# A change to a kernel

A Trainium2 kernel in Tile for eight cores. Each change is traced through the code before it is run; then its result is given, and at the end why.

## The inputs

From the reference program:

~~~python
D_MODEL = 1024
BATCH = 1
SEQ = 512
DEPTH = 1
HEAD_DIM = 64
N_FOX_HEADS = 8
N_DIL_HEADS = 8
FOX_WIDTH = N_FOX_HEADS * HEAD_DIM
DIL_WIDTH = N_DIL_HEADS * HEAD_DIM
MIX_WIDTH = FOX_WIDTH + DIL_WIDTH
IN_WIDTH = 3 * FOX_WIDTH + N_FOX_HEADS + 3 * DIL_WIDTH
DILATION_PATTERNS = ((128, 1), (512, 4), (2048, 16))
Q_BLOCK = 128
RMS_EPS = 1e-6
NEG_INF = -1e30
PEER_HEADS = 8
PEER_NKEYS = 128
PEER_EXPERTS = PEER_NKEYS * PEER_NKEYS
PEER_TOPK = 16
PEER_QDIM = 256
PEER_HALF = PEER_QDIM // 2
PEER_CHUNK = 128
kernel_name = "hybrid_fox_dilated_peer_block"
_drawn_inputs = setup_float32
def setup_float32(seed: int = 0) -> dict:
    key = jax.random.key(0)
    ks = jax.random.split(key, 14)
    f32 = jnp.float32
    sd = D_MODEL ** -0.5
    x = jax.random.normal(ks[0], (BATCH, SEQ, D_MODEL), f32)
    norm1_g = 1.0 + 0.05 * jax.random.normal(ks[1], (DEPTH, D_MODEL), f32)
    w_in = jnp.concatenate([
        sd * jax.random.normal(ks[2], (DEPTH, D_MODEL, 3 * FOX_WIDTH), f32),
        0.1 * sd * jax.random.normal(ks[3], (DEPTH, D_MODEL, N_FOX_HEADS), f32),
        sd * jax.random.normal(ks[4], (DEPTH, D_MODEL, 3 * DIL_WIDTH), f32),
    ], axis=-1)
    b_forget = 3.0 + 0.1 * jax.random.normal(ks[5], (DEPTH, N_FOX_HEADS), f32)
    w_out = MIX_WIDTH ** -0.5 * jax.random.normal(ks[6], (DEPTH, MIX_WIDTH, D_MODEL), f32)
    norm2_g = 1.0 + 0.05 * jax.random.normal(ks[7], (DEPTH, D_MODEL), f32)
    peer_wq = sd * jax.random.normal(ks[8], (DEPTH, D_MODEL, PEER_HEADS * PEER_QDIM), f32)
    peer_subkeys = PEER_HALF ** -0.5 * jax.random.normal(ks[9], (DEPTH, PEER_HEADS, 2, PEER_NKEYS, PEER_HALF), f32)
    peer_u = sd * jax.random.normal(ks[10], (DEPTH, PEER_EXPERTS, D_MODEL), f32)
    peer_v = (PEER_HEADS ** -0.5) * jax.random.normal(ks[11], (DEPTH, PEER_EXPERTS, D_MODEL), f32)
    normf_g = 1.0 + 0.05 * jax.random.normal(ks[12], (D_MODEL,), f32)
    return {"x": x, "norm1_g": norm1_g, "w_in": w_in, "b_forget": b_forget, "w_out": w_out,
            "norm2_g": norm2_g, "peer_wq": peer_wq, "peer_subkeys": peer_subkeys,
            "peer_u": peer_u, "peer_v": peer_v, "normf_g": normf_g}
def setup_float32(seed=0):
    import zlib
    import numpy as np
    out = dict(_drawn_inputs(seed))
    spreads = {}
    factors = {'b_forget': 23.76}
    for name, (base, spread) in spreads.items():
        noise = np.random.default_rng([zlib.crc32(name.encode()), seed]).standard_normal(out[name].shape)
        drawn = base * np.exp(spread * noise) if base else spread * noise
        out[name] = __import__('jax').numpy.asarray(drawn.astype(out[name].dtype))
    for name, factor in factors.items():
        out[name] = (out[name] * factor).astype(out[name].dtype)
    return out
def setup_inputs():
    return {k: jnp.asarray(v).astype(jnp.bfloat16) for k, v in setup_float32(0).items()}
~~~

## The kernel

This version passes the check below.

~~~python
import numpy as np
import ml_dtypes
from concourse import bass, mybir
F32 = mybir.dt.float32
BF = mybir.dt.bfloat16
U32 = mybir.dt.uint32
ALU = mybir.AluOpType
ACTF = mybir.ActivationFunctionType
AX = mybir.AxisListType
GROUPS = [list(range(8))]
ALL = ("core_a", "core_b", "hbm")
EPS = 1e-6
BIG = 1e30
def input_shard_spec():
    return {
        "b_forget": (None, ALL),
        "peer_wq": (None, None, ALL),
        "peer_subkeys": (None, ALL, None, None, None),
        "peer_u": (None, ALL, None),
        "peer_v": (None, ALL, None),
    }
def _dil_tables():
    dist = 384 + np.arange(128)[:, None] - np.arange(512)[None, :]
    mult = ((dist <= 128).astype(np.int32) + (dist % 4 == 0) + (dist % 16 == 0)) * (dist >= 0)
    out = np.empty((8, 128, 512), np.float32)
    for h in range(8):
        bias = np.log(np.maximum(mult, 1)) - 2.0 ** (-(h + 1)) * dist
        out[h] = -np.where(mult > 0, bias, -BIG)
    return out.reshape(8 * 128, 512)
def kernel(tc, ins, outs):
    nc = tc.nc
    out = outs[0]
    bf = ml_dtypes.bfloat16
    eye = np.eye(128, dtype=np.float32)
    seli = (np.arange(128)[:, None] % 16 == np.arange(128)[None, :] % 16)
    iot8 = np.tile(np.repeat(np.arange(128), 8), (128, 1))
    cbf = np.concatenate([eye, BIG * np.triu(np.ones((128, 128)), 1), seli], 1).astype(bf)
    c_iota = nc.inline_tensor(iot8.astype(bf), name="c_iota")
    c_bf = nc.inline_tensor(cbf, name="c_bf")
    cf = np.concatenate([np.triu(np.ones((128, 128))), np.ones((128, 128)), eye,
                         np.tile(np.arange(128), (128, 2)).astype(np.uint32).view(np.float32)], 1).astype(np.float32)
    c_f = nc.inline_tensor(cf, name="c_f")
    c_dil = nc.inline_tensor(_dil_tables(), name="c_dil")
    x = ins["x"][0]
    w_in = ins["w_in"][0]
    w_out = ins["w_out"][0]
    u_loc = ins["peer_u"][0]
    v_loc = ins["peer_v"][0]
    wq_loc = ins["peer_wq"][0]
    sk_loc = ins["peer_subkeys"][0, 0]
    sp = nc.sync.partition_id()
    with tc.sbuf_pool(name="const", bufs=1) as cp, tc.sbuf_pool(name="big", bufs=1) as bp, \
            tc.sbuf_pool(name="work", bufs=2) as wp, tc.sbuf_pool(name="ov", bufs=1) as ov, \
            tc.psum_pool(name="pst", bufs=2) as pst, tc.psum_pool(name="psa", bufs=4) as psa, \
            tc.psum_pool(name="psb", bufs=2) as psb:
        nc.scalar.preload_act_table_set("natural_log_exp_and_others")
        x_sb = ov.tile([128, 4, 1024], BF, name="x_sb", offset=32768)
        cbf_sb = cp.tile([128, 384], BF, name="cbf_sb")
        for t in range(4):
            nc.sync.dma_start(out=x_sb[:, t, :], in_=x[128 * t:128 * (t + 1), :])
            if t == 0:
                nc.sync.dma_start(out=cbf_sb[:], in_=c_bf[:, :])
        ident, mask_sb = cbf_sb[:, 0:128], cbf_sb[:, 128:256]
        sel_sb = cbf_sb[:, 256:384]
        grows = cp.tile([24, 128], BF, name="grows")
        nc.gpsimd.dma_start(out=grows[0:8, :], in_=ins["norm1_g"][0].rearrange("(o p) -> o p", p=128))
        nc.gpsimd.dma_start(out=grows[8:16, :], in_=ins["norm2_g"][0].rearrange("(o p) -> o p", p=128))
        nc.gpsimd.dma_start(out=grows[16:24, :], in_=ins["normf_g"].rearrange("(o p) -> o p", p=128))
        bfor = cp.tile([128, 1], BF, name="bfor")
        nc.gpsimd.dma_start(out=bfor[:], in_=ins["b_forget"][0:1, :].broadcast_to([128, 1]))
        w_sb = ov.tile([128, 8, 385], BF, name="w_sb", offset=57344)
        def load_w(i, c0, n):
            nc.sync.dma_start(out=w_sb[:, :, i:i + n],
                              in_=w_in[:, bass.ds(sp * n + c0, n)].rearrange("(o p) c -> p o c", p=128))
        load_w(128, 512, 64)
        load_w(192, 2056, 64)
        load_w(256, 1024, 64)
        load_w(320, 2568, 64)
        load_w(384, 1536, 1)
        load_w(0, 0, 64)
        load_w(64, 1544, 64)
        cf_sb = cp.tile([128, 640], F32, name="cf_sb")
        nc.sync.dma_start(out=cf_sb[:], in_=c_f[:, :])
        tri_sb, ones_sb, identf = cf_sb[:, 0:128], cf_sb[:, 128:256], cf_sb[:, 256:384]
        iotau_sb = cf_sb[:, 384:640].bitcast(U32).rearrange("p (a b) -> p a b", a=2)
        dil_sb = cp.tile([128, 512], F32, name="dil_sb")
        nc.sync.dma_start(out=dil_sb[:], in_=c_dil[bass.ds(sp * 128, 128), :])
        wo_sb = ov.tile([128, 8, 1024], BF, name="wo_sb", offset=98304)
        nc.sync.dma_start(out=wo_sb[0:64], in_=w_out[0:512, :].rearrange("(r p) d -> p r d", p=64))
        nc.sync.dma_start(out=wo_sb[64:128], in_=w_out[512:1024, :].rearrange("(r p) d -> p r d", p=64))
        xo_sb = bp.tile([64, 1024], BF, name="xo_sb")
        for t in range(4):
            nc.sync.dma_start(out=xo_sb[16 * t:16 * t + 16, :], in_=x[bass.ds(sp * 16 + 128 * t, 16), :])
        u_sb = ov.tile([128, 16, 1024], BF, name="u_sb", offset=0)
        for b in range(8):
            nc.sync.dma_start(out=u_sb[:, 2 * b:2 * b + 2, :],
                              in_=u_loc[256 * b:256 * (b + 1), :].rearrange("(i p) d -> p i d", p=128))
        wq_sb = bp.tile([128, 8, 256], BF, name="wq_sb")
        nc.sync.dma_start(out=wq_sb[:], in_=wq_loc.rearrange("(o p) c -> p o c", p=128))
        sk_sb = bp.tile([128, 2, 128], BF, name="sk_sb")
        nc.sync.dma_start(out=sk_sb[:], in_=sk_loc.rearrange("h k d -> k h d"))
        gfb = cp.tile([16, 1024], BF, name="gfb")
        nc.sync.dma_start(out=gfb[:], in_=ins["normf_g"][:].unsqueeze(0).broadcast_to([16, 1024]))
        iota_sb = cp.tile([128, 128, 8], BF, name="iota_sb")
        nc.sync.dma_start(out=iota_sb[:], in_=c_iota[:, :].rearrange("p (c t) -> p c t", t=8))
        epsc = cp.tile([128, 1], F32, name="epsc")
        nc.vector.memset(epsc[:], EPS)
        warm = cp.tile([128, 512], BF, name="warm")
        nc.vector.memset(warm[:], 0.0)
        wps = psb.tile([128, 512], F32, name="wps", tag="psb")
        for _ in range(14):
            nc.tensor.matmul(wps[:], lhsT=warm[:, 0:128], rhs=warm[:], start=True, stop=True)
        def rms_rstd(dst, ssq, n):
            nc.scalar.activation(dst, ssq, ACTF.Ln, bias=epsc[0:n, :], scale=1.0 / 1024)
            nc.scalar.activation(dst, dst, ACTF.Exp, scale=-0.5)
        ssq = cp.tile([128, 4], F32, name="ssq")
        rstd = cp.tile([128, 4], F32, name="rstd")
        xn = ov.tile([128, 4, 1024], BF, name="xn", offset=40960)
        xnT = ov.tile([128, 8, 512], BF, name="xnT", offset=49152)
        tps = [psa.tile([128, 2, 4, 128], BF, name="tp", tag="psa") for _ in range(4)]
        for t in range(4):
            junk = ov.tile([128, 1024], BF, name="junk", offset=65536 + 2048 * t)
            if t % 2 == 0:
                nc.scalar.activation(junk[:], x_sb[:, t, :], ACTF.Square, accum_out=ssq[:, t:t + 1])
            else:
                nc.vector.tensor_tensor_reduce(out=junk[:], in0=x_sb[:, t, :], in1=x_sb[:, t, :], scale=1.0, scalar=0.0,
                                               op0=ALU.mult, op1=ALU.add, accum_out=ssq[:, t:t + 1])
            rms_rstd(rstd[:, t:t + 1], ssq[:, t:t + 1], 128)
            nc.vector.tensor_scalar(out=xn[:, t, :], in0=x_sb[:, t, :], scalar1=rstd[:, t:t + 1], scalar2=None,
                                    op0=ALU.mult)
            for d in range(8):
                nc.tensor.transpose(tps[d // 2][:, d % 2, t, :], xn[:, t, 128 * d:128 * d + 128], ident)
        gps = pst.tile([128, 24], BF, name="gps", tag="pst")
        nc.tensor.transpose(gps[:], grows[:], ident[0:24, 0:24])
        gT = cp.tile([128, 24], F32, name="gT")
        nc.vector.tensor_copy(gT[:], gps[:])
        def evac_g(dst, ps, d, k):
            if k % 2:
                nc.scalar.activation(dst, ps, ACTF.Copy, scale=gT[:, d:d + 1])
            else:
                nc.vector.tensor_scalar(out=dst, in0=ps, scalar1=gT[:, d:d + 1], scalar2=None, op0=ALU.mult)
        for d in range(8):
            evac_g(xnT[:, d, :], tps[d // 2][:, d % 2].rearrange("p t c -> p (t c)"), d, d)
        qT = bp.tile([128, 512], BF, name="qT")
        kT = bp.tile([128, 512], BF, name="kT")
        def proj_qk(i, dst):
            ps = psb.tile([128, 512], F32, name="ps_qk", tag="psb")
            for d in range(8):
                nc.tensor.matmul(ps[:], lhsT=w_sb[:, d, 128 * i:128 * i + 128], rhs=xnT[:, d, :],
                                 start=(d == 0), stop=(d == 7))
            if i == 0:
                nc.scalar.activation(dst[:], ps[:], ACTF.Copy, scale=-0.125)
            else:
                nc.vector.tensor_copy(dst[:], ps[:])
        proj_qk(1, kT)
        vaug = bp.tile([128, 4, 2, 65], BF, name="vaug")
        nc.gpsimd.memset(vaug[:, :, :, 64:65], 1.0)
        zf = cp.tile([128, 4], F32, name="zf")
        for t in range(4):
            ps = psa.tile([128, 129], F32, name="ps_v", tag="psa")
            for d in range(8):
                nc.tensor.matmul(ps[:], lhsT=xnT[:, d, 128 * t:128 * t + 128], rhs=w_sb[:, d, 256:385],
                                 start=(d == 0), stop=(d == 7))
            nc.vector.tensor_scalar(out=zf[:, t:t + 1], in0=ps[:, 128:129], scalar1=bfor[:], scalar2=None,
                                    op0=ALU.add)
            nc.any.tensor_copy(vaug[:, t, :, 0:64], ps[:, 0:128].rearrange("p (a b) -> p a b", a=2))
        proj_qk(0, qT)
        az = cp.tile([128, 4], F32, name="az")
        nc.scalar.activation(az[:], zf[:], ACTF.Abs)
        nc.scalar.activation(az[:], az[:], ACTF.Exp, scale=-1.0)
        nc.scalar.activation(az[:], az[:], ACTF.Ln, bias=1.0)
        logf = cp.tile([128, 4], F32, name="logf")
        nc.vector.scalar_tensor_tensor(out=logf[:], in0=zf[:], scalar=0.0, in1=az[:], op0=ALU.min, op1=ALU.subtract)
        lpre = cp.tile([128, 4], F32, name="lpre")
        nc.vector.memset(lpre[:, 0:1], 0.0)
        for j in range(3):
            nc.vector.tensor_tensor(out=lpre[:, j + 1:j + 2], in0=lpre[:, j:j + 1], in1=logf[:, j:j + 1], op=ALU.add)
        ccol = cp.tile([128, 4], F32, name="ccol")
        cb = cp.tile([128, 512], F32, name="cb")
        def cumsum():
            cc_ps = psb.tile([128, 4], F32, name="cc_ps", tag="psb")
            nc.tensor.matmul(cc_ps[:], lhsT=tri_sb, rhs=logf[:], start=True, stop=False)
            nc.tensor.matmul(cc_ps[:], lhsT=ones_sb, rhs=lpre[:], start=False, stop=True)
            nc.vector.tensor_copy(ccol[:], cc_ps[:])
            cps = psb.tile([128, 512], F32, name="cps", tag="psb")
            for j in range(4):
                nc.tensor.matmul(cps[:, 128 * j:128 * j + 128], lhsT=ccol[:, j:j + 1].broadcast_to([128, 128]),
                                 rhs=identf, start=True, stop=True)
            nc.vector.tensor_copy(cb[:], cps[:])
        o_sb = bp.tile([128, 4, 128], BF, name="o_sb")
        def attend(qb, hd):
            W = 128 * (qb + 1)
            pr = slice(64 * hd, 64 * hd + 64)
            s_ps = psa.tile([128, 512], F32, name="s_ps", tag="psa")
            nc.tensor.matmul(s_ps[:, 0:W], lhsT=qT[pr, 128 * qb:128 * qb + 128], rhs=kT[pr, 0:W],
                             start=True, stop=(hd == 1))
            if hd == 0:
                nc.tensor.matmul(s_ps[:, W - 128:W], lhsT=ident, rhs=mask_sb, start=False, stop=True)
            s_sb = wp.tile([128, 512], F32, name="s_sb", bufs=3)
            nm = wp.tile([128, 1], F32, name="nm", bufs=4)
            bias = cb[:, 0:W] if hd == 0 else dil_sb[:, 512 - W:512]
            nc.vector.tensor_tensor_reduce(out=s_sb[:, 0:W], in0=s_ps[:, 0:W], in1=bias, scale=1.0, scalar=3e38,
                                           op0=ALU.add, op1=ALU.min, accum_out=nm[:])
            p_sb = wp.tile([128, 512], BF, name="p_sb", bufs=3)
            nc.scalar.activation(p_sb[:, 0:W], s_sb[:, 0:W], ACTF.Exp, bias=nm[:], scale=-1.0)
            pt_ps = pst.tile([128, 512], BF, name="pt_ps", tag="pst")
            for kb in range(qb + 1):
                nc.tensor.transpose(pt_ps[:, 128 * kb:128 * kb + 128], p_sb[:, 128 * kb:128 * kb + 128], ident)
            pT = wp.tile([128, 512], BF, name="pT", bufs=3)
            nc.any.tensor_copy(pT[:, 0:W], pt_ps[:, 0:W])
            o_ps = psb.tile([128, 65], F32, name="o_ps", tag="psb")
            for kb in range(qb + 1):
                nc.tensor.matmul(o_ps[:], lhsT=pT[:, 128 * kb:128 * kb + 128], rhs=vaug[:, kb, hd, :],
                                 start=(kb == 0), stop=(kb == qb))
            rz = wp.tile([128, 1], F32, name="rz", bufs=4)
            nc.vector.reciprocal(rz[:], o_ps[:, 64:65])
            nc.vector.tensor_scalar(out=o_sb[:, qb, 64 * hd:64 * hd + 64], in0=o_ps[:, 0:64], scalar1=rz[:],
                                    scalar2=None, op0=ALU.mult)
        cumsum()
        for qb, hd in [(3, 1), (2, 1), (3, 0), (1, 1), (2, 0), (0, 1), (1, 0), (0, 0)]:
            attend(qb, hd)
        mx = ov.tile([16, 8, 4, 128], BF, name="mx", offset=40960)
        with tc.collective(replica_groups=GROUPS, shared_outs=[mx[:]], sems=1, stream="e1") as cc:
            inc = cc.remote_dma_broadcast_einops(mx[:], o_sb[:], remote_sem=cc.sems[0],
                                                 rearrange="R (S p) t h -> S p R t h")
            cc.wait_inc(cc.sems[0], inc, acquire=[mx[:]])
        uT = ov.tile([128, 16, 8, 128], BF, name="uT", offset=65536)
        def u_block(i):
            up = pst.tile([128, 8, 128], BF, name="up", tag="pst")
            for d in range(8):
                last = nc.tensor.transpose(up[:, d, :], u_sb[:, i, 128 * d:128 * d + 128], ident)
            nc.any.tensor_copy(uT[:, i, :, :], up[:])
            return last
        for i in range(3):
            last = u_block(i)
        mt_ps = pst.tile([128, 8, 4, 16], BF, name="mt_ps", tag="pst")
        with tc.issue_after(last.ins):
            for r in range(8):
                for t in range(4):
                    nc.tensor.transpose(mt_ps[:, r, t, :], mx[:, r, t, :], ident[0:16, 0:16])
        mT = bp.tile([128, 8, 64], BF, name="mT")
        nc.vector.tensor_copy(mT[:], mt_ps[:].rearrange("p r t q -> p r (t q)"))
        h_sb = bp.tile([64, 1024], F32, name="h_sb")
        ssq2 = cp.tile([64, 2], F32, name="ssq2")
        xn2 = bp.tile([64, 1024], BF, name="xn2")
        hps = []
        for n in range(2):
            cs = slice(512 * n, 512 * n + 512)
            h_ps = psa.tile([64, 512], F32, name="h_ps", tag="psa")
            nc.tensor.matmul(h_ps[:], lhsT=ident[0:64, 0:64], rhs=xo_sb[:, cs], start=True, stop=False)
            for r in range(8):
                nc.tensor.matmul(h_ps[:], lhsT=mT[:, r, :], rhs=wo_sb[:, r, cs], start=False, stop=(r == 7))
            junk2 = wp.tile([64, 512], BF, name="junk2")
            nc.scalar.activation(junk2[:], h_ps[:], ACTF.Square, accum_out=ssq2[:, n:n + 1])
            hps.append(h_ps)
        nc.vector.tensor_tensor(out=ssq2[:, 0:1], in0=ssq2[:, 0:1], in1=ssq2[:, 1:2], op=ALU.add)
        rstd2 = cp.tile([64, 1], F32, name="rstd2")
        rms_rstd(rstd2[:], ssq2[:, 0:1], 64)
        nc.vector.tensor_scalar(out=xn2[:, 0:512], in0=hps[0][:], scalar1=rstd2[:], scalar2=None, op0=ALU.mult)
        nc.scalar.activation(xn2[:, 512:1024], hps[1][:], ACTF.Copy, scale=rstd2[:])
        for n in range(2):
            nc.vector.tensor_copy(h_sb[:, 512 * n:512 * n + 512], hps[n][:])
        xg = ov.tile([128, 4, 1024], BF, name="xg", offset=49152)
        with tc.collective(replica_groups=GROUPS, shared_outs=[xg[:]], sems=1, stream="e2") as cc:
            inc = cc.remote_dma_broadcast_einops(xg[:], xn2[:], remote_sem=cc.sems[0],
                                                 repeat="R (t p) d -> S (R p) t d", sizes={"t": 4})
            cc.wait_inc(cc.sems[0], inc, acquire=[xg[:]])
        for i in range(3, 9):
            last = u_block(i)
        skT = bp.tile([128, 2, 128], BF, name="skT")
        skp = pst.tile([128, 2, 128], BF, name="skp", tag="pst")
        for p in range(2):
            nc.tensor.transpose(skp[:, p, :], sk_sb[:, p, :], ident)
        nc.any.tensor_copy(skT[:], skp[:])
        xT = bp.tile([128, 8, 512], BF, name="xT")
        with tc.issue_after(last.ins):
            for dd in range(4):
                tp = psa.tile([128, 2, 4, 128], BF, name="tp", tag="psa")
                for e in range(2):
                    d = 2 * dd + e
                    for t in range(4):
                        nc.tensor.transpose(tp[:, e, t, :], xg[:, t, 128 * d:128 * d + 128], ident)
                    evac_g(xT[:, d, :], tp[:, e].rearrange("p t c -> p (t c)"), d + 8, d)
        rects = [(0, 1, 16), (1, 1, 8), (2, 2, 5), (4, 4, 3), (8, 8, 1)]
        NC_ = sum(n * b for _, n, b in rects)
        rrs = []
        for half in range(2):
            q2 = bp.tile([128, 2, 256], BF, name="q2", bufs=2)
            ps = psb.tile([128, 2, 256], F32, name="ps_q2", tag="psb")
            for p in range(2):
                for d in range(8):
                    nc.tensor.matmul(ps[:, p, :], lhsT=wq_sb[:, d, 128 * p:128 * p + 128],
                                     rhs=xT[:, d, 256 * half:256 * half + 256], start=(d == 0), stop=(d == 7))
                if p == 0:
                    nc.scalar.copy(q2[:, p, :], ps[:, p, :])
                else:
                    nc.vector.tensor_copy(q2[:, p, :], ps[:, p, :])
            vals = bp.tile([128, 2, 2, 16], F32, name="vals", bufs=2)
            for t in range(2):
                s_ps = psb.tile([128, 2, 128], F32, name="sc_ps", tag="psb")
                for p in range(2):
                    nc.tensor.matmul(s_ps[:, p, :], lhsT=q2[:, p, 128 * t:128 * t + 128], rhs=skT[:, p, :],
                                     start=True, stop=True)
                pk = wp.tile([128, 2, 128], F32, name="pk")
                nc.vector.scalar_tensor_tensor(out=pk[:].bitcast(U32), in0=s_ps[:].bitcast(U32), scalar=0xFFFFFF80,
                                               in1=iotau_sb, op0=ALU.bitwise_and, op1=ALU.bitwise_or)
                for p in range(2):
                    nc.vector.max(out=vals[:, t, p, 0:8], in_=pk[:, p, :])
                    pk2 = wp.tile([128, 128], F32, name="pk2")
                    nc.vector.match_replace(out=pk2[:], in_to_replace=vals[:, t, p, 0:8], in_values=pk[:, p, :],
                                            imm_value=-3e38)
                    nc.vector.max(out=vals[:, t, p, 8:16], in_=pk2[:])
            idx = bp.tile([128, 2, 2, 16], U32, name="idx", bufs=2)
            nc.vector.tensor_scalar(out=idx[:], in0=vals[:].bitcast(U32), scalar1=127, scalar2=None,
                                    op0=ALU.bitwise_and)
            nc.vector.tensor_scalar(out=idx[:, :, 0, :], in0=idx[:, :, 0, :], scalar1=7, scalar2=None,
                                    op0=ALU.logical_shift_left)
            dv = bp.tile([128, 2, 2, 16], F32, name="dv", bufs=2)
            nc.vector.tensor_tensor(out=dv[:], in0=vals[:], in1=vals[:, :, :, 0:1].broadcast_to([128, 2, 2, 16]),
                                    op=ALU.subtract)
            nc.vector.tensor_scalar(out=dv[:, :, 0, :], in0=dv[:, :, 0, :], scalar1=-0.015625, scalar2=None,
                                    op0=ALU.add)
            cd = bp.tile([128, 2, NC_], F32, name="cd", bufs=2)
            ci = bp.tile([128, 2, NC_], U32, name="ci", bufs=2)
            o = 0
            for a0, n, b in rects:
                src_a = dv[:, :, 0, a0:a0 + n].unsqueeze(3).broadcast_to([128, 2, n, b])
                src_b = dv[:, :, 1, 0:b].unsqueeze(2).broadcast_to([128, 2, n, b])
                ia = idx[:, :, 0, a0:a0 + n].unsqueeze(3).broadcast_to([128, 2, n, b])
                ib = idx[:, :, 1, 0:b].unsqueeze(2).broadcast_to([128, 2, n, b])
                dsti = slice(o, o + n * b)
                nc.vector.tensor_tensor(out=cd[:, :, dsti].rearrange("p t (a b) -> p t a b", a=n), in0=src_a,
                                        in1=src_b, op=ALU.add)
                nc.vector.tensor_tensor(out=ci[:, :, dsti].rearrange("p t (a b) -> p t a b", a=n), in0=ia,
                                        in1=ib, op=ALU.bitwise_or)
                o += n * b
            nc.vector.scalar_tensor_tensor(out=cd[:].bitcast(U32), in0=cd[:].bitcast(U32), scalar=0xFFFFC000,
                                           in1=ci[:], op0=ALU.bitwise_and, op1=ALU.bitwise_or)
            top = bp.tile([128, 2, 16], F32, name="top", bufs=2)
            for t in range(2):
                nc.vector.max(out=top[:, t, 0:8], in_=cd[:, t, :])
                cd2 = wp.tile([128, NC_], F32, name="cd2")
                nc.vector.match_replace(out=cd2[:], in_to_replace=top[:, t, 0:8], in_values=cd[:, t, :],
                                        imm_value=-3e38)
                nc.vector.max(out=top[:, t, 8:16], in_=cd2[:])
            ge = bp.tile([128, 2, 16], F32, name="ge", bufs=2)
            gz = bp.tile([128, 2], F32, name="gz", bufs=2)
            nc.scalar.activation(ge[:], top[:], ACTF.Exp)
            ids = bp.tile([128, 2, 2, 16], U32, name="ids", bufs=2)
            nc.vector.tensor_scalar(out=ids[:, 0], in0=top[:].bitcast(U32), scalar1=7, scalar2=127,
                                    op0=ALU.logical_shift_right, op1=ALU.bitwise_and)
            nc.vector.tensor_scalar(out=ids[:, 1], in0=top[:].bitcast(U32), scalar1=127, scalar2=None,
                                    op0=ALU.bitwise_and)
            rt = bp.tile([128, 2, 48], BF, name="rt", bufs=2)
            nc.vector.tensor_copy(rt[:, :, 0:32].rearrange("p t (j k) -> p j t k", j=2), ids[:])
            nc.vector.tensor_reduce(out=gz[:], in_=ge[:], axis=AX.X, op=ALU.add)
            nc.vector.reciprocal(gz[:], gz[:])
            nc.vector.tensor_tensor(out=rt[:, :, 32:48], in0=ge[:], in1=gz[:].unsqueeze(2).broadcast_to([128, 2, 16]),
                                    op=ALU.mult)
            rr = bp.tile([16, 8, 2, 48], BF, name="rr", bufs=2)
            with tc.collective(replica_groups=GROUPS, shared_outs=[rr[:]], sems=1, stream=f"e3{half}") as cc:
                inc = cc.remote_dma_broadcast_einops(rr[:], rt[:], remote_sem=cc.sems[0],
                                                     rearrange="R (S q) t f -> S q R t f")
                cc.wait_inc(cc.sems[0], inc, acquire=[rr[:]])
            rrs.append(rr)
        for i in range(9, 16):
            u_block(i)
        v_sb = ov.tile([128, 16, 1024], BF, name="v_sb", offset=0)
        for b in range(4):
            nc.sync.dma_start(out=v_sb[:, 4 * b:4 * b + 4, :],
                              in_=v_loc[512 * b:512 * (b + 1), :].rearrange("(i p) d -> p i d", p=128))
        aT = ov.tile([128, 16, 512], BF, name="aT", offset=32768)
        def hid(lo, hi):
            for i in range(lo, hi):
                ps = psa.tile([128, 512], F32, name="hid_ps", tag="psa")
                for d in range(8):
                    last = nc.tensor.matmul(ps[:], lhsT=uT[:, i, d, :], rhs=xT[:, d, :], start=(d == 0), stop=(d == 7))
                lastg = nc.scalar.activation(aT[:, i, :], ps[:], ACTF.Gelu)
            return last, lastg
        grs = []
        def gates(half, after):
            rr = rrs[half]
            ro_ps = pst.tile([128, 3, 2, 16], BF, name="ro_ps", tag="pst")
            rc = bp.tile([16, 2, 3, 8, 16], BF, name="rc", bufs=2)
            with tc.issue_after(after.ins):
                for t in range(2):
                    nc.vector.tensor_copy(rc[:, t].rearrange("q j r k -> q r j k"),
                                          rr[:, :, t, :].rearrange("q r (j k) -> q r j k", j=3))
                    for j in range(3):
                        nc.tensor.transpose(ro_ps[:, j, t, :], rc[:, t, j].rearrange("q r k -> q (r k)"),
                                            ident[0:16, 0:16])
            ro = bp.tile([128, 3, 32], BF, name="ro", bufs=2)
            nc.vector.tensor_copy(ro[:], ro_ps[:].rearrange("p j t q -> p j (t q)"))
            gT_sb = ov.tile([128, 8, 16, 32], BF, name="gT_sb", offset=49152 + 8192 * half)
            for q in range(4):
                oh = wp.tile([128, 2, 128, 8], BF, name="oh", bufs=3)
                def bc(j):
                    return ro[:, j, 8 * q:8 * q + 8].unsqueeze(1).broadcast_to([128, 128, 8])
                nc.vector.tensor_tensor(out=oh[:, 0], in0=iota_sb[:], in1=bc(0), op=ALU.is_equal)
                nc.vector.tensor_tensor(out=oh[:, 1], in0=iota_sb[:], in1=bc(1), op=ALU.is_equal)
                lastv = nc.vector.tensor_tensor(out=oh[:, 1], in0=oh[:, 1], in1=bc(2), op=ALU.mult)
                for g in range(2):
                    g_ps = psb.tile([128, 4, 128], F32, name="g_ps", tag="psb")
                    for tt in range(4):
                        t = 4 * g + tt
                        nc.tensor.matmul(g_ps[:, tt, :], lhsT=oh[:, 1, :, t], rhs=oh[:, 0, :, t],
                                         start=True, stop=True)
                    t0 = 8 * q + 4 * g
                    nc.any.tensor_copy(gT_sb[:, :, :, t0:t0 + 4].rearrange("p s i t -> p t (s i)"), g_ps[:])
            gr = ov.tile([128, 8, 16, 32], BF, name="gr", offset=98304 + 8192 * half)
            with tc.collective(replica_groups=GROUPS, shared_outs=[gr[:]], sems=1, stream=f"e4{half}") as cc:
                inc = cc.remote_dma_broadcast_einops(gr[:], gT_sb[:], remote_sem=cc.sems[0],
                                                     rearrange="R p S i t -> S p R i t")
                cc.wait_inc(cc.sems[0], inc, acquire=[gr[:]])
            grs.append(gr)
            return lastv
        h, _ = hid(0, 5)
        gates(0, h)
        h, _ = hid(5, 9)
        lastv = gates(1, h)
        _, lastg = hid(9, 16)
        h16 = ov.tile([16, 4, 1024], F32, name="h16", offset=49152)
        for t in range(4):
            nc.sync.dma_start(out=h16[:, t, :], in_=h_sb[16 * t:16 * t + 16, :])
        with tc.issue_after(lastv.ins):
            for half in range(2):
                for i in range(16):
                    a = aT[:, i, 256 * half:256 * half + 256].rearrange("p (t s q) -> p t s q", t=2, s=8)
                    nc.vector.tensor_tensor(out=a, in0=a,
                                            in1=grs[half][:, :, i, :].rearrange("p s (t q) -> p t s q", t=2),
                                            op=ALU.mult)
        with tc.issue_after(lastg.ins):
            nc.scalar.preload_act_table_set("natural_log_exp_and_others")
        for t in range(4):
            pe_sb = ov.tile([128, 2, 512], BF, name="pe_sb", offset=65536 + 8192 * t)
            rs = ov.tile([128, 2, 512], BF, name="rs", offset=67584 + 8192 * t)
            hf = wp.tile([16, 2, 512], F32, name="hf", bufs=1)
            ssf = wp.tile([16, 2], F32, name="ssf")
            for n in range(2):
                ps = psa.tile([128, 512], F32, name="pe_ps", tag="psa")
                for i in range(16):
                    nc.tensor.matmul(ps[:], lhsT=aT[:, i, 128 * t:128 * t + 128],
                                     rhs=v_sb[:, i, 512 * n:512 * n + 512], start=(i == 0), stop=(i == 15))
                nc.scalar.copy(pe_sb[:, n, 0:256], ps[:, 0:256])
                nc.vector.tensor_copy(pe_sb[:, n, 256:512], ps[:, 256:512])
                with tc.collective(replica_groups=GROUPS, shared_outs=[rs[:, n, :]], sems=1, stream=f"e5{t}{n}") as cc:
                    inc = cc.remote_dma_broadcast_einops(rs[:, n, :], pe_sb[:, n, :], remote_sem=cc.sems[0],
                                                         rearrange="R (S p) d -> S (R p) d")
                    cc.wait_inc(cc.sems[0], inc, acquire=[rs[:, n, :]])
                rd = psb.tile([128, 512], F32, name="rd_ps", tag="psb")
                nc.tensor.matmul(rd[:], lhsT=sel_sb, rhs=rs[:, n, :], start=True, stop=True)
                nc.vector.tensor_tensor(out=hf[:, n, :], in0=rd[0:16, :], in1=h16[:, t, 512 * n:512 * n + 512], op=ALU.add)
                jf = wp.tile([16, 512], F32, name="jf")
                nc.scalar.activation(jf[:], hf[:, n, :], ACTF.Square, accum_out=ssf[:, n:n + 1])
            nc.vector.tensor_tensor(out=ssf[:, 0:1], in0=ssf[:, 0:1], in1=ssf[:, 1:2], op=ALU.add)
            rf = wp.tile([16, 1], F32, name="rf")
            rms_rstd(rf[:], ssf[:, 0:1], 16)
            of = ov.tile([16, 1024], BF, name="of", offset=69632 + 8192 * t)
            nc.vector.scalar_tensor_tensor(out=of[:], in0=hf[:].rearrange("p n c -> p (n c)"), scalar=rf[:],
                                           in1=gfb[:], op0=ALU.mult, op1=ALU.mult)
            og = ov.tile([128, 1024], BF, name="og", offset=71680 + 8192 * t)
            with tc.collective(replica_groups=GROUPS, shared_outs=[og[:]], sems=1, stream=f"e6{t}") as cc:
                inc = cc.remote_dma_broadcast_einops(og[:], of[:], remote_sem=cc.sems[0],
                                                     repeat="R p d -> S (R p) d")
                cc.wait_inc(cc.sems[0], inc, acquire=[og[:]])
            nc.sync.dma_start(out=out[0, 128 * t:128 * t + 128, :], in_=og[:])
~~~

## The check

Each version is built for the chip and then run in the instruction-level simulator with its race detector on. The run must end, and the outputs must be finite and agree with the reference within bounds. A version can fail by a data race, a semaphore race, a deadlock, NaN or inf, wrong values, a read of memory that it has not written, or a refusal by the build. The simulator fills memory that was never written with NaN and refuses most reads of bytes that still belong to an earlier tile. Tile gives a tile its slot at its first write; tiles of one tag take their slots in the order in which the code first writes them, while other ready work may be reordered; a deadlock over slots is found when the kernel is built. The race detector takes semaphore waits and drains, with what follows from them, as order. Queue order serves between TensorE's matmuls and transposes, except in the row-tile case below; on another engine it does not order a compute instruction's write after an earlier compute instruction's read, whatever the distance. It also counts as data races, when nothing orders them, two engines on one PSUM bank and 32-partition quadrant, reads included; two matmuls from different row tiles of one tiling mode into one bank and quadrant; and two Pool instructions in which different Q7 cores both read or both write the same 16 partitions, the cores being counted from each operand's start partition. A wait on an engine's compute instruction covers its earlier compute instructions. Most reads of SBUF or PSUM bytes last written under another tensor's name are refused, padding included.

## Change 1, to the kernel above

~~~diff
--- before.py
+++ after.py
@@ -58,7 +58,7 @@
         cbf_sb = cp.tile([128, 384], BF, name="cbf_sb")
         for t in range(4):
             nc.sync.dma_start(out=x_sb[:, t, :], in_=x[128 * t:128 * (t + 1), :])
-            if t == 0:
+            if t == 2:
                 nc.sync.dma_start(out=cbf_sb[:], in_=c_bf[:, :])
         ident, mask_sb = cbf_sb[:, 0:128], cbf_sb[:, 128:256]
         sel_sb = cbf_sb[:, 256:384]
@@ -74,11 +74,11 @@
                               in_=w_in[:, bass.ds(sp * n + c0, n)].rearrange("(o p) c -> p o c", p=128))
         load_w(128, 512, 64)
         load_w(192, 2056, 64)
+        load_w(0, 0, 64)
+        load_w(64, 1544, 64)
         load_w(256, 1024, 64)
         load_w(320, 2568, 64)
         load_w(384, 1536, 1)
-        load_w(0, 0, 64)
-        load_w(64, 1544, 64)
         cf_sb = cp.tile([128, 640], F32, name="cf_sb")
         nc.sync.dma_start(out=cf_sb[:], in_=c_f[:, :])
         tri_sb, ones_sb, identf = cf_sb[:, 0:128], cf_sb[:, 128:256], cf_sb[:, 256:384]
@@ -91,14 +91,16 @@
         xo_sb = bp.tile([64, 1024], BF, name="xo_sb")
         for t in range(4):
             nc.sync.dma_start(out=xo_sb[16 * t:16 * t + 16, :], in_=x[bass.ds(sp * 16 + 128 * t, 16), :])
-        u_sb = ov.tile([128, 16, 1024], BF, name="u_sb", offset=0)
-        for b in range(8):
-            nc.sync.dma_start(out=u_sb[:, 2 * b:2 * b + 2, :],
-                              in_=u_loc[256 * b:256 * (b + 1), :].rearrange("(i p) d -> p i d", p=128))
         wq_sb = bp.tile([128, 8, 256], BF, name="wq_sb")
         nc.sync.dma_start(out=wq_sb[:], in_=wq_loc.rearrange("(o p) c -> p o c", p=128))
         sk_sb = bp.tile([128, 2, 128], BF, name="sk_sb")
         nc.sync.dma_start(out=sk_sb[:], in_=sk_loc.rearrange("h k d -> k h d"))
+        u_sb = ov.tile([128, 16, 1024], BF, name="u_sb", offset=0)
+        def load_u(lo, hi):
+            for b in range(lo, hi):
+                nc.sync.dma_start(out=u_sb[:, 2 * b:2 * b + 2, :],
+                                  in_=u_loc[256 * b:256 * (b + 1), :].rearrange("(i p) d -> p i d", p=128))
+        load_u(0, 3)
         gfb = cp.tile([16, 1024], BF, name="gfb")
         nc.sync.dma_start(out=gfb[:], in_=ins["normf_g"][:].unsqueeze(0).broadcast_to([16, 1024]))
         iota_sb = cp.tile([128, 128, 8], BF, name="iota_sb")
@@ -108,7 +110,7 @@
         warm = cp.tile([128, 512], BF, name="warm")
         nc.vector.memset(warm[:], 0.0)
         wps = psb.tile([128, 512], F32, name="wps", tag="psb")
-        for _ in range(14):
+        for _ in range(11):
             nc.tensor.matmul(wps[:], lhsT=warm[:, 0:128], rhs=warm[:], start=True, stop=True)
         def rms_rstd(dst, ssq, n):
             nc.scalar.activation(dst, ssq, ACTF.Ln, bias=epsc[0:n, :], scale=1.0 / 1024)
@@ -135,7 +137,7 @@
         gT = cp.tile([128, 24], F32, name="gT")
         nc.vector.tensor_copy(gT[:], gps[:])
         def evac_g(dst, ps, d, k):
-            if k % 2:
+            if k in (1, 4, 6):
                 nc.scalar.activation(dst, ps, ACTF.Copy, scale=gT[:, d:d + 1])
             else:
                 nc.vector.tensor_scalar(out=dst, in0=ps, scalar1=gT[:, d:d + 1], scalar2=None, op0=ALU.mult)
@@ -153,6 +155,7 @@
             else:
                 nc.vector.tensor_copy(dst[:], ps[:])
         proj_qk(1, kT)
+        proj_qk(0, qT)
         vaug = bp.tile([128, 4, 2, 65], BF, name="vaug")
         nc.gpsimd.memset(vaug[:, :, :, 64:65], 1.0)
         zf = cp.tile([128, 4], F32, name="zf")
@@ -164,7 +167,6 @@
             nc.vector.tensor_scalar(out=zf[:, t:t + 1], in0=ps[:, 128:129], scalar1=bfor[:], scalar2=None,
                                     op0=ALU.add)
             nc.any.tensor_copy(vaug[:, t, :, 0:64], ps[:, 0:128].rearrange("p (a b) -> p a b", a=2))
-        proj_qk(0, qT)
         az = cp.tile([128, 4], F32, name="az")
         nc.scalar.activation(az[:], zf[:], ACTF.Abs)
         nc.scalar.activation(az[:], az[:], ACTF.Exp, scale=-1.0)
@@ -176,17 +178,18 @@
         for j in range(3):
             nc.vector.tensor_tensor(out=lpre[:, j + 1:j + 2], in0=lpre[:, j:j + 1], in1=logf[:, j:j + 1], op=ALU.add)
         ccol = cp.tile([128, 4], F32, name="ccol")
-        cb = cp.tile([128, 512], F32, name="cb")
         def cumsum():
             cc_ps = psb.tile([128, 4], F32, name="cc_ps", tag="psb")
             nc.tensor.matmul(cc_ps[:], lhsT=tri_sb, rhs=logf[:], start=True, stop=False)
             nc.tensor.matmul(cc_ps[:], lhsT=ones_sb, rhs=lpre[:], start=False, stop=True)
             nc.vector.tensor_copy(ccol[:], cc_ps[:])
-            cps = psb.tile([128, 512], F32, name="cps", tag="psb")
+            cps = psa.tile([128, 512], F32, name="cps", tag="psa")
             for j in range(4):
                 nc.tensor.matmul(cps[:, 128 * j:128 * j + 128], lhsT=ccol[:, j:j + 1].broadcast_to([128, 128]),
                                  rhs=identf, start=True, stop=True)
-            nc.vector.tensor_copy(cb[:], cps[:])
+            cb = cp.tile([128, 512], F32, name="cb")
+            nc.scalar.copy(cb[:], cps[:])
+            return cb
         o_sb = bp.tile([128, 4, 128], BF, name="o_sb")
         def attend(qb, hd):
             W = 128 * (qb + 1)
@@ -216,22 +219,28 @@
             nc.vector.reciprocal(rz[:], o_ps[:, 64:65])
             nc.vector.tensor_scalar(out=o_sb[:, qb, 64 * hd:64 * hd + 64], in0=o_ps[:, 0:64], scalar1=rz[:],
                                     scalar2=None, op0=ALU.mult)
-        cumsum()
-        for qb, hd in [(3, 1), (2, 1), (3, 0), (1, 1), (2, 0), (0, 1), (1, 0), (0, 0)]:
+        cb = cumsum()
+        for qb, hd in [(3, 1), (2, 1), (1, 1), (3, 0), (2, 0), (0, 1), (1, 0), (0, 0)]:
             attend(qb, hd)
+        nc.vector.tensor_copy(u_sb[0:1, 6:16:2, 0:1], o_sb[0:1, 0, 0:1].unsqueeze(1).broadcast_to([1, 5, 1]))
+        load_u(3, 8)
         mx = ov.tile([16, 8, 4, 128], BF, name="mx", offset=40960)
         with tc.collective(replica_groups=GROUPS, shared_outs=[mx[:]], sems=1, stream="e1") as cc:
             inc = cc.remote_dma_broadcast_einops(mx[:], o_sb[:], remote_sem=cc.sems[0],
                                                  rearrange="R (S p) t h -> S p R t h")
             cc.wait_inc(cc.sems[0], inc, acquire=[mx[:]])
         uT = ov.tile([128, 16, 8, 128], BF, name="uT", offset=65536)
-        def u_block(i):
+        def u_block(i, after=None):
             up = pst.tile([128, 8, 128], BF, name="up", tag="pst")
             for d in range(8):
                 last = nc.tensor.transpose(up[:, d, :], u_sb[:, i, 128 * d:128 * d + 128], ident)
-            nc.any.tensor_copy(uT[:, i, :, :], up[:])
+            if after is None:
+                nc.any.tensor_copy(uT[:, i, :, :], up[:])
+            else:
+                with tc.issue_after(after[i % 2].ins):
+                    (nc.scalar.copy if i % 2 else nc.vector.tensor_copy)(uT[:, i, :, :], up[:])
             return last
-        for i in range(3):
+        for i in range(4):
             last = u_block(i)
         mt_ps = pst.tile([128, 8, 4, 16], BF, name="mt_ps", tag="pst")
         with tc.issue_after(last.ins):
@@ -256,17 +265,18 @@
         nc.vector.tensor_tensor(out=ssq2[:, 0:1], in0=ssq2[:, 0:1], in1=ssq2[:, 1:2], op=ALU.add)
         rstd2 = cp.tile([64, 1], F32, name="rstd2")
         rms_rstd(rstd2[:], ssq2[:, 0:1], 64)
-        nc.vector.tensor_scalar(out=xn2[:, 0:512], in0=hps[0][:], scalar1=rstd2[:], scalar2=None, op0=ALU.mult)
-        nc.scalar.activation(xn2[:, 512:1024], hps[1][:], ACTF.Copy, scale=rstd2[:])
-        for n in range(2):
-            nc.vector.tensor_copy(h_sb[:, 512 * n:512 * n + 512], hps[n][:])
+        aft0 = nc.vector.tensor_scalar(out=xn2[:, 0:512], in0=hps[0][:], scalar1=rstd2[:], scalar2=None, op0=ALU.mult)
+        aft1 = nc.scalar.activation(xn2[:, 512:1024], hps[1][:], ACTF.Copy, scale=rstd2[:])
+        with tc.issue_after(aft0.ins):
+            for n in range(2):
+                nc.vector.tensor_copy(h_sb[:, 512 * n:512 * n + 512], hps[n][:])
         xg = ov.tile([128, 4, 1024], BF, name="xg", offset=49152)
         with tc.collective(replica_groups=GROUPS, shared_outs=[xg[:]], sems=1, stream="e2") as cc:
             inc = cc.remote_dma_broadcast_einops(xg[:], xn2[:], remote_sem=cc.sems[0],
                                                  repeat="R (t p) d -> S (R p) t d", sizes={"t": 4})
             cc.wait_inc(cc.sems[0], inc, acquire=[xg[:]])
-        for i in range(3, 9):
-            last = u_block(i)
+        for i in range(4, 9):
+            last = u_block(i, (aft0, aft1))
         skT = bp.tile([128, 2, 128], BF, name="skT")
         skp = pst.tile([128, 2, 128], BF, name="skp", tag="pst")
         for p in range(2):
~~~

### Trace

1. The diff, hunk by hunk.
   - The `cbf_sb` DMA goes out after x tile 2 instead of tile 0.
   - The loads of `w_sb` columns 0:128 move ahead of columns 256:385.
   - `u_sb` is created after `wq_sb` and `sk_sb`. Only `load_u(0, 3)` runs there.
   - Warm-up matmuls drop from 14 to 11.
   - `evac_g` uses ScalarE for k in (1, 4, 6).
   - `proj_qk(0, qT)` moves ahead of the v loop.
   - `cps` moves from tag psb to psa. `cb` is created inside `cumsum`, filled by ScalarE and returned.
   - Attend order: (1,1) now precedes (3,0).
   - A VectorE copy writes five `u_sb` elements, then `load_u(3, 8)` follows.
   - `u_block` gains `after`, and the counts become 4 and 5.
   - The `h_sb` copies get an edge to `aft0`.

2. DMA order. Does any reader run ahead of its load? `ident` is first read by the transposes of `xn`. The DMA into `cbf_sb` is traced before them, under the same tile name, so Tile emits a wait on its completion. All seven `load_w` calls still write 128:192, 192:256, 0:64, 64:128, 256:320, 320:384 and 384:385, which together cover 0:385. `proj_qk(0)` reads 0:128, and both of those loads are traced earlier. All are covered.

3. Warm-up: `wps` still gets at least one start=True matmul and no reader. The count carries no value.

4. `evac_g`. For d = 4 ScalarE reads `tps[2][:, 0]`, and for d = 5 VectorE reads `tps[2][:, 1]`, in the same bank. `tps[3]` has the same split with d = 6 and 7. The PSUM page says that two engines on one bank and quadrant collide, reads included. Tile's bank tracker serialises any same-bank pair of different engines within a tensor, so each pair gets a semaphore. d = 2 and 3 are now both VectorE on `tps[1]`. The operand form `activation(dst, ps, ACTF.Copy, scale=gT[:, d:d+1])` is a [128,1] fp32 pointer scale on a PSUM input, legal for ScalarE. The k values for `xT` are the same d values, with the same closure.

5. Tag psb, two slots. First-write order is wps (slot 0), ps_qk for k (slot 1), ps_qk for q (slot 0, after wps), cc_ps (slot 1, after the `kT` copy), then o_ps of (3,1) (slot 0, after the `qT` copy). None of these releases depends on a later psb tile. No cycle.

6. Tag psa, four slots. The four `tps` come first, then four ps_v, then cps, then s_ps for (3,1), (2,1), (1,1), (3,0) and so on. Does cps block something it needs? It needs `ccol`, from cc_ps, from `logf` and `lpre`, from `zf`, from all four ps_v, which precede it. Its own slot is that of ps_v[0], freed by the `zf` add and the `vaug` copy. s_ps of (3,1) takes ps_v[1]'s slot. The fourth s_ps, (3,0), takes the slot after (1,1), and the next one takes cps's slot, released by `nc.scalar.copy(cb[:], cps[:])`, which waits only on the four cps matmuls. No cycle.
   The four cps matmuls each carry start=True on disjoint columns and nothing accumulates afterwards, so cleared bits do no harm.

7. The name `cb`. Inside `cumsum` it is local. `attend` reads the `cb` of `kernel`, bound by `cb = cumsum()` before the first `attend`. The tile is [128, 512] fp32 in `cp`, the same size as before, so no space is added. ScalarE writes it, and the hd == 0 VectorE read at (3,0) comes later under the same tile, which gives a semaphore wait.

8. Attend order. Each call writes its own `o_sb[:, qb, 64*hd:64*hd+64]`. All eight (qb, hd) pairs still occur, so `o_sb` is complete.

9. The poke. The destination `u_sb[0:1, 6:16:2, 0:1]` picks 6, 8, 10, 12, 14, shape [1, 5, 1]. The source `o_sb[0:1, 0, 0:1]` is [1, 1], becomes [1, 1, 1], and broadcasts to [1, 5, 1]. Both are bf16 in SBUF at partition 0, aligned to 2 bytes, with dim 0 alone giving partitions. The source element was written by `attend(0, 0)`, the last call, also on VectorE. The vector page warns that queue order does not make a same-engine read-after-write safe. Tile tracks RAW and sets the wait.

10. Does a poked value survive in `u_sb`? b = 3 writes blocks 6 and 7, b = 4 blocks 8 and 9, b = 5 blocks 10 and 11, b = 6 blocks 12 and 13, b = 7 blocks 14 and 15. Each contains exactly one poked element, so each of the five DMAs has a WAW dependency on the poke and overwrites it fully. The poke is a delay device whose values vanish. b = 0..2 wrote blocks 0..5; with 3..7 all sixteen are filled.

11. Reads of `u_sb`. `u_block(0..3)` reads blocks 0..3, from b = 0 and 1. `u_block(4..8)` reaches blocks 6..8, from b = 3 and 4, traced before. Blocks 9..15 likewise. The tile spans bytes 0..32767 of ov, and `x_sb` begins at 32768. `v_sb` overlays it later, after the last transposes release it.

12. Does holding the SP queue block something the poke needs? The poke needs attention, whose inputs `dil_sb`, `cf_sb` and `w_sb` are traced before the late loads. DMAs traced after, `v_sb`, `h16` and the stores to `out`, are not inputs of attention. Exchange e1 itself needs `o_sb`. No cross-core cycle shows.

13. Tag pst and the new edges. Order: up0, up1, up2, up3, mt_ps, up4, up5, up6, up7, up8, skp. The copies of up0..up3 have no edge, so mt_ps gets up2's slot freely. up4 takes up3's slot, and its copy waits for `aft0`. `aft0` needs h_ps, `mT` and mt_ps, all ahead of up4. up5 takes mt_ps's slot, freed by the `mT` copy; its ScalarE copy follows `aft1`. up6 needs up4's copy, hence `aft0`. The h_ps matmuls need nothing from up4 or later. No cycle.
    Engine match: even i uses `nc.vector.tensor_copy` with `aft0` on VectorE, odd i uses `nc.scalar.copy` with `aft1` on ScalarE. Both `.ins` come from instruction returns, the same form as `lastv.ins` and `lastg.ins`.

14. `h_sb` copies. Both are VectorE after `aft0`. hps[1] is read by `aft1` on ScalarE and then by VectorE in the same bank; the bank tracker orders them. The two h_ps slots release afterwards, and `xT`'s `tp` tiles have two other slots meanwhile, so nothing circles.

15. Forecast. Nothing found fails. The riskiest new access is the poke into `u_sb` beside the delayed loads; it closes by `load_u(3, 8)` overwriting all of blocks 6..15 with a tracked WAW wait. The next risk is the pst order with edges to `aft0` and `aft1`, closed by mt_ps preceding up4. A pass is expected.

Verdict before the run: it passes the check (chance of passing: 93 in 100).

### Result

The version passed the check.

## Why change 1 passed

A near version was refused by the build:

~~~text
AssertionError: custom_op TENSOR_TENSOR_REDUCE_ADD_MIN: in0 and in1 are both PSUM; copy one to SBUF first
~~~

From that version to this one:

~~~diff
--- before.py
+++ after.py
@@ -188,5 +188,7 @@
                 nc.tensor.matmul(cps[:, 128 * j:128 * j + 128], lhsT=ccol[:, j:j + 1].broadcast_to([128, 128]),
                                  rhs=identf, start=True, stop=True)
-            return cps
+            cb = cp.tile([128, 512], F32, name="cb")
+            nc.scalar.copy(cb[:], cps[:])
+            return cb
         o_sb = bp.tile([128, 4, 128], BF, name="o_sb")
         def attend(qb, hd):
@@ -214,6 +216,8 @@
                 nc.tensor.matmul(o_ps[:], lhsT=pT[:, 128 * kb:128 * kb + 128], rhs=vaug[:, kb, hd, :],
                                  start=(kb == 0), stop=(kb == qb))
-            nc.vector.tensor_scalar(out=o_sb[:, qb, 64 * hd:64 * hd + 64], in0=o_ps[:, 0:64],
-                                    scalar1=o_ps[:, 64:65], scalar2=None, op0=ALU.divide)
+            rz = wp.tile([128, 1], F32, name="rz", bufs=4)
+            nc.vector.reciprocal(rz[:], o_ps[:, 64:65])
+            nc.vector.tensor_scalar(out=o_sb[:, qb, 64 * hd:64 * hd + 64], in0=o_ps[:, 0:64], scalar1=rz[:],
+                                    scalar2=None, op0=ALU.mult)
         cb = cumsum()
         for qb, hd in [(3, 1), (2, 1), (1, 1), (3, 0), (2, 0), (0, 1), (1, 0), (0, 0)]:
~~~

The place nearest to breaking is the first operand pair of the hd == 0 attention. `tensor_tensor_reduce(... in0=s_ps[:, 0:W], in1=bias ...)` already takes `s_ps` from PSUM, and for hd == 0 `bias = cb[:, 0:W]`. The near version ended `cumsum` with `return cps`, so `cb` was the PSUM tile itself, and the build refused it: "in0 and in1 are both PSUM; copy one to SBUF first".

This version allocates `cb` in `cp`, which is an SBUF pool, and fills it by `nc.scalar.copy(cb[:], cps[:])` before returning it. The rule comes from the message. The PSUM page states the matching chip rule: a VectorE instruction may take at most one tensor input from PSUM, and on trn2 a second one reads as zeros without an error.

The near version also divided by `o_ps[:, 64:65]` directly. The message names the reduce, so that line is not shown to be at fault; pointer scalars do not count as tensor inputs on the PSUM page.

The other risk, the one-element writes into `u_sb`, holds because they hit blocks 6, 8, 10, 12 and 14, and `load_u(3, 8)` rewrites blocks 6 to 15 afterwards, under the same tile name.

The trace in hindsight. Step 7 comes nearest: it says `cb` is a tile in `cp` filled by ScalarE, but checks its space and order, not that `in1` must lie outside PSUM because `in0` is `s_ps`. The forecast therefore rested on ordering, and the operand rule went unstated.

Step 6 is false in "the next one takes cps's slot": with four psa slots, cps, (3,1), (2,1) and (1,1) fill them, so (3,0) itself takes cps's slot. Its release by the `cb` copy still holds, so no cycle follows.

Steps 9 to 11 recount correctly: five poked elements, five later loads. The pass settles the slot order with the `aft0` and `aft1` edges in step 13.

To carry over. When a change moves or returns a tile that a VectorE instruction reads beside a PSUM operand, check which memory that tile is in, since only one tensor input may come from PSUM.
